# A change to a kernel

A Trainium2 kernel in Tile. Each change is traced through the code before it is run; then its result is given, and at the end why.

## The inputs

From the reference program:

~~~python
D_MODEL = 1024
BATCH = 1
SEQ = 512
DEPTH = 1
N_MEM = 256
A_HEADS = 4
A_HEAD_DIM = 64
A_V_DIM = 2 * A_HEAD_DIM
B_GROUPS = ((128, 1), (512, 4), (2048, 16))
B_HEADS_PER_GROUP = 4
B_HEAD_DIM = 128
C_HEADS = 4
C_HEAD_DIM = 128
N_BRANCHES = 3
BRANCH_WIDTH = 512
D_FF = -(-8 * D_MODEL // (3 * 256)) * 256
Q_BLOCK = 128
EPS = 1e-6
ALIBI_MAX_BIAS = 8.0
A_QK_COLS = A_HEADS * 2 * A_HEAD_DIM
A_V_COLS = A_HEADS * A_V_DIM
B_COLS = len(B_GROUPS) * B_HEADS_PER_GROUP * B_HEAD_DIM
C_Q_COLS = C_HEADS * C_HEAD_DIM
IN_SIZES = (A_QK_COLS, A_QK_COLS, A_V_COLS, B_COLS, B_COLS, B_COLS, C_Q_COLS)
D_IN = sum(IN_SIZES)
DEPTH_2 = 2
CHUNK = 64
D_MIX = D_MODEL
D_A = D_MIX // 2
D_B = D_MIX - D_A
HGRN_KDIM = 128
HGRN_HEADS = D_A // HGRN_KDIM
HGRN_VDIM = D_A // HGRN_HEADS
POOL_WINDOWS = (2, 4, 8, 16)
POOL_GROUPS = len(POOL_WINDOWS)
POOL_CH = D_B // POOL_GROUPS
D_IN_2 = 4 * D_A + D_B
D_FF_2 = ((8 * D_MODEL // 3) + 127) // 128 * 128
XA_HEADS = 4
def setup_inputs(seed=0):
    out = dict(first_inputs(seed))
    for name, value in second_inputs(seed + 1).items():
        if name != "x":
            out[name + "_2"] = value
    return out
def setup_inputs(seed=0):
    import zlib
    import numpy as np
    out = dict(_drawn_inputs(seed))
    spreads = {}
    factors = {'b_gate': 8.0,
     'a_q_norm': 4.396,
     'a_k_norm': 4.758,
     'a_lambda_k1': 8.0,
     'a_lambda_q2': 8.0,
     'a_subln': 4.902,
     'b_q_norm': 8.0,
     'b_k_norm': 8.0,
     'mem_norm': 8.0,
     'c_q_norm': 8.0,
     'c_k_norm': 8.0,
     'norm_ffn': 2.847,
     'xa_norm_2': 5.387,
     'mem_norm_2': 3.686,
     'ffn2_norm_2': 4.833}
    for name, (base, spread) in spreads.items():
        noise = np.random.default_rng([zlib.crc32(name.encode()), seed]).standard_normal(out[name].shape)
        drawn = base * np.exp(spread * noise) if base else spread * noise
        out[name] = __import__('jax').numpy.asarray(drawn.astype(out[name].dtype))
    for name, factor in factors.items():
        out[name] = (out[name] * factor).astype(out[name].dtype)
    return out
~~~

## The kernel

This version passes the check below. Parts that the changes do not touch are left out, as marked.

~~~python
from contextlib import ExitStack
import numpy as np
import concourse.bass as bass
import concourse.tile as tile
from concourse import mybir
F32 = mybir.dt.float32
F32R = mybir.dt.float32r
U32 = mybir.dt.uint32
I32 = mybir.dt.int32
U8 = mybir.dt.uint8
AF = mybir.ActivationFunctionType
ALU = mybir.AluOpType
AX = mybir.AxisListType
T, D, F, M = 512, 1024, 2816, 256
FT = F // 128
EPS = 1e-6
NEG = -1.0e30
FGROUPS = ((0, 8), (8, 8), (16, 6))
POOLW = (2, 4, 8, 16)
COLS = [
    ("norm_mix", 8), ("mem_norm", 8), ("norm_ffn", 8), ("b_gate", 24),
    ("a_q_norm", 1), ("a_k_norm", 1), ("a_subln", 1), ("b_q_norm", 1), ("b_k_norm", 1),
# ... lines 23 to 27 left out
COL = {}
NCOL = 0
# ... lines 30 to 32 left out
def wstat(w):
    k, m = w.shape
    return np.ascontiguousarray(
        w.reshape(k // 128, 128, m // 128, 128).transpose(2, 1, 0, 3)
    ).reshape(m // 128, 128, k)
def wmov(w):
    k, m = w.shape
    return np.ascontiguousarray(w.reshape(k // 128, 128, m).transpose(1, 0, 2)).reshape(128, -1)
def layout(i):
    a = {}
    perm = np.arange(T).reshape(128, 4).T.reshape(-1)
    x = i["x"][0]
    a["x"] = np.ascontiguousarray(x[perm].T).reshape(8, 128, T)
    a["mem"] = np.ascontiguousarray(i["mem"][0].T).reshape(8, 128, M)
    a["mem2"] = np.ascontiguousarray(i["mem_2"][0].T).reshape(8, 128, M)
    cols = np.zeros((128, NCOL), np.float32)
    for n, w in COLS:
        v = np.asarray(i[n], np.float32).reshape(-1)
        if v.size == 64:
            v = np.concatenate([v, v])
        cols[:, COL[n]:COL[n] + w] = v.reshape(w, 128).T
    a["cols"] = cols
    w = i["w_in"][0]
    aq, ak, av, bq, bk, bv, cq = np.split(w, np.cumsum([512, 512, 512, 1536, 1536, 1536]).tolist(), axis=1)
    units = []
    for h in range(4):
        s = slice(h * 128, h * 128 + 128)
        units.append(wmov(np.concatenate([aq[:, s], ak[:, s], av[:, s]], 1)))
    for j in range(4):
        for g in range(3):
            s = slice(g * 512 + j * 128, g * 512 + j * 128 + 128)
            units.append(wmov(np.concatenate([bq[:, s], bk[:, s], bv[:, s]], 1)))
    a["units"] = np.stack(units)
    a["wcq"] = wmov(cq)
    wm = i["w_mem_kv"][0]
    a["wck"], a["wcv"] = wmov(wm[:, :512]), wmov(wm[:, 512:])
    a["wgate"] = wstat(i["w_gate"][0])
    a["wbranch"] = np.stack([wstat(i["w_branch"][0, g]) for g in range(3)])
    a["wout"] = wstat(i["w_out"][0])
    a["w1"] = np.stack([wstat(i["w_ffn_gate"][0])] + [wstat(i[f"ffn{n}_w1_2"][l]) for l in range(2) for n in (1, 2)])
    a["w3"] = np.stack([wstat(i["w_ffn_up"][0])] + [wstat(i[f"ffn{n}_w3_2"][l]) for l in range(2) for n in (1, 2)])
    a["w2"] = np.stack([wstat(i["w_ffn_down"][0])] + [wstat(i[f"ffn{n}_w2_2"][l]) for l in range(2) for n in (1, 2)])
    wi = i["w_in_2"]
    a["wmix"] = np.stack([wstat(np.concatenate([wi[l][:, :1024], wi[l][:, 1536:]], 1)) for l in range(2)])
    a["wmixi"] = np.stack([wmov(wi[l][:, 1024:1536]) for l in range(2)])
    a["wpool"] = np.ascontiguousarray(i["pool_w_2"].transpose(0, 2, 1, 3)).reshape(2, 128, 512)
    a["wout2"] = np.stack([wstat(i["w_out_2"][l]) for l in range(2)])
    a["xwq"] = np.stack([wstat(i["xa_wq_2"][l]) for l in range(2)])
    a["xwk"] = np.stack([wstat(i["xa_wkv_2"][l][:, :1024]) for l in range(2)])
    a["xwv"] = np.stack([np.stack([wmov(i["xa_wkv_2"][l][:, 1024 + 512 * c:1536 + 512 * c]) for c in range(2)]) for l in range(2)])
    a["xwo"] = np.stack([wstat(i["xa_wo_2"][l]) for l in range(2)])
    a.update(constants())
    return a
def constants():
    s = np.arange(128)
    tok = lambda r, ss: 4 * ss + r
    delta = np.arange(-3, 4)
    dist = np.abs(4 * (s[None, None, :] - s[:, None, None]) + delta[None, :, None]).astype(np.float32)
    dist = dist.reshape(128, 896)
    ba = np.zeros((4, 128, 896), np.float32)
    for h in range(4):
        ba[h] = -(np.float32(2.0 ** (-8.0 * (h + 1) / 4)) * dist)
    bb = np.zeros((4, 128, 896 + 256), np.float32)
    ds = np.abs(s[None, :] - s[:, None])
    sl = np.exp2(-8.0 * np.arange(1, 13, dtype=np.float32) / 12).astype(np.float32)
    for j in range(4):
        bb[j][:, :896] = np.where(dist <= 64, -(sl[j] * dist), np.float32(NEG))
        d4 = (4 * ds).astype(np.float32)
        bb[j][:, 896:1024] = np.where(ds <= 64, -(sl[4 + j] * d4), np.float32(NEG))
        bb[j][:, 1024:] = np.where(ds % 4 == 0, -(sl[8 + j] * d4), np.float32(NEG))
    mk = np.zeros((128, 7, 64), np.float32)
    for n in range(7):
        h = 1 << n
        t = np.arange(128).reshape(-1, 2 * h)[:, h:].reshape(-1)
        m = (s[:, None] // (2 * h) == t[None, :] // (2 * h)) & (s[:, None] % (2 * h) < h)
        mk[:, n] = m
    ci = np.zeros((128, 64), np.float32)
    for j, w in enumerate(POOLW):
        ci[:, j * 16:(j + 1) * 16] = (np.float32(1.0) / np.minimum(np.arange(1, 17), w).astype(np.float32))[None]
    return {
        "bias_a": ba, "bias_b": bb, "masks": mk.reshape(128, 448), "cinv": ci,
        "ident": np.eye(128, dtype=np.float32),
    }
class Job:
    def __init__(self, gen):
        self.gen, self.done, self.res = gen, False, None
    def step(self):
        try:
            return next(self.gen)
        except StopIteration as e:
            self.done, self.res = True, e.value
            return 0.0
class Jobs:
    def __init__(self, tc):
        self.tc, self.queue, self.late, self.tails = tc, [], [], []
        self.due = self.since = 0.0
    def add(self, gen):
        j = Job(gen)
        self.queue.append(j)
        return j
    def defer(self, after, gen):
        j = Job(gen)
        self.late.append([after, j])
        return j
    def step(self):
        if self.late and (self.late[0][0] <= 0 or not self.queue):
            j = self.late.pop(0)[1]
            while not j.done:
                j.step()
            return 0.0
        if not self.queue:
            return None
        j = self.queue[0]
        t = j.step()
        if j.done:
            self.queue.pop(0)
        for l in self.late:
            l[0] -= t
        return t
    def pump(self, us):
        self.due += us
        while self.due > 0:
            t = self.step()
            if t is None:
                self.due = 0.0
                return
            self.due -= t
    def need(self, *jobs):
        for j in jobs:
            while not j.done:
                self.step()
    def tail(self, gen):
        j = Job(gen)
        self.tails.append(j)
        return j
    def step_tails(self):
        if self.tails:
            with self.tc.high_priority(offset=TP):
                self.tails[0].step()
            if self.tails[0].done:
                self.tails.pop(0)
    def finish(self, scale=1.0):
        while self.tails:
            self.step_tails()
            self.pump(scale)
    def weave(self, gen, scale=1.0):
        while True:
            try:
                with self.tc.high_priority(offset=HP):
                    gap = next(gen)
            except StopIteration as e:
                return e.value
            self.since += gap
            if self.since >= 1.0:
                self.since = 0.0
                self.step_tails()
            self.pump(gap * scale)
class Builder:
    def __init__(self, ctx, tc, t, out, dbg=None, plan=None):
        self.tc, self.nc, self.t, self.out, self.dbg = tc, tc.nc, t, out, dbg or {}
        p = lambda name, bufs, **k: ctx.enter_context(tc.tile_pool(name=name, bufs=bufs, **k))
        PS = bass.MemoryType.PSUM
        self.const = p("const", 1)
        self.wpool = p("wpool", 3)
        self.s4 = p("s4", S4)
        self.wk = p("wk", 2)
        self.st = p("st", 4)
        self.jobs = Jobs(tc)
        self.plan, self.used, self.fetched = plan, [], []
        self.keep = p("dram", 1, space=bass.MemoryType.DRAM).tile([2, 8, 128, 512], F32, name="keep")
        self.pmm = p("pmm", NMM, space=PS)
        self.po = p("po", NPO, space=PS)
        self.ps = p("ps", NPS, space=PS)
    def pair(self, name):
        return self.s4.tile([128, 2, 512], F32R, tag="s4", name=name)
    def f4(self, name, shape=(128, 1024)):
        return self.s4.tile(list(shape), F32, tag="s4", name=name)
    def r4(self, name, shape=(128, 1024)):
        return self.s4.tile(list(shape), F32R, tag="s4", name=name)
    def zt(self, name):
        return self.wk.tile([128, 1024], F32, tag="z", name=name, bufs=NZ)
    def ptile(self, name, shape):
        return self.wk.tile(list(shape), F32R, tag="pt", name=name, bufs=NPT)
    def f2(self, name, n=512):
        return self.wk.tile([128, 528], F32, tag="f2", name=name, bufs=NF2)[:, :n]
    def stat(self, name, n=16):
        return self.st.tile([128, n], F32, tag="stat", name=name, bufs=16)
    def astat(self, name):
        return self.st.tile([128, 16], F32, tag="astat", name=name, bufs=8)
    def bank(self, name, n=512):
        return self.pmm.tile([128, n], F32, tag="mm", name=name)
    def sbank(self, name, n=512):
        return self.ps.tile([128, n], F32, tag="ps", name=name)
    def col(self, name, i=0):
        c = COL[name] + i
        return self.cols[:, c:c + 1]
    def split(self, hi, lo, src, scale=None):
        nc = self.nc
        if scale is None:
            nc.scalar.copy(hi, src)
            nc.vector.tensor_tensor(lo, src, hi.bitcast(F32), op=ALU.subtract)
        else:
            nc.scalar.activation(hi, src, AF.Copy, scale=scale)
            nc.vector.scalar_tensor_tensor(lo, src, scale, hi.bitcast(F32), op0=ALU.mult, op1=ALU.subtract)
    def mm3(self, out, ah, al, bh, bl, start, stop):
        mm = self.nc.tensor.matmul
        mm(out, ah, bh, start=start, stop=False)
        mm(out, ah, bl, start=False, stop=False)
        mm(out, al, bh, start=False, stop=stop)
    def wload(self, name, *idx, cols=None):
        key = (name, idx, cols)
        self.used.append(key)
        if self.plan is None:
            return self.wfetch(key)
        n = len(self.used)
        assert self.plan[n - 1] == key
        while len(self.fetched) < min(n + AHEAD, len(self.plan)):
            self.fetched.append(self.wfetch(self.plan[len(self.fetched)]))
        return self.fetched[n - 1]
    def wfetch(self, key):
        name, idx, cols = key
        src = self.t[name]
        for i in idx:
            src = src[i]
        if cols:
            src = src[:, cols[0]:cols[1]]
        n = src.shape[-1]
        raw = self.wpool.tile([128, 1024], F32, tag="wraw", name="wraw", bufs=WRAW)
        hi = self.wpool.tile([128, 1024], F32R, tag="whi", name="whi", bufs=WHL)
        lo = self.wpool.tile([128, 1024], F32R, tag="wlo", name="wlo", bufs=WHL)
        self.nc.sync.dma_start(out=raw[:, :n], in_=src)
        self.split(hi[:, :n], lo[:, :n], raw[:, :n])
        return hi, lo
    def rsqrt(self, y, v, n):
        nc = self.nc
        h = self.stat("rs_h")[:, :n]
        t = self.stat("rs_t")[:, :n]
        nc.vector.tensor_scalar(h, v, -0.5, None, op0=ALU.mult)
        nc.vector.tensor_scalar(y.bitcast(U32), v.bitcast(U32), 1, None, op0=ALU.logical_shift_right)
        nc.vector.tensor_scalar(y.bitcast(I32), y.bitcast(I32), -1, 0x5F3759DF, op0=ALU.mult, op1=ALU.add)
        for _ in range(3):
            nc.vector.tensor_tensor(t, y, y, op=ALU.mult)
            nc.vector.tensor_tensor(t, t, h, op=ALU.mult)
            nc.vector.scalar_tensor_tensor(y, t, 1.5, y, op0=ALU.add, op1=ALU.mult)
    def colsum_rsqrt(self, sq, nt, ones):
        ps = self.sbank("ms")
        self.colsum(ps, 0, sq, nt, ones)
        return self.mean_rsqrt(ps, nt)[:, :nt]
    def colsum(self, ps, c, sq, nt, ones):
        for b in range(nt):
            self.nc.tensor.matmul(ps[:, c + b:c + b + 1], sq[:, b * 128:(b + 1) * 128], ones, start=True, stop=True)
    def mean_rsqrt(self, ps, n):
        v = self.stat("ms_v")[:, :n]
        self.nc.vector.tensor_scalar(v, ps[:, :n], EPS, None, op0=ALU.add)
        r = self.st.tile([128, 8], F32, tag="rt", name="rt", bufs=6)
        self.rsqrt(r[:, :n], v, n)
        return r
    def bcast(self, r, nt):
        nc = self.nc
        ps = self.sbank("bc")
        for b in range(nt):
            nc.tensor.matmul(ps[:, b * 128:(b + 1) * 128], r[:, b:b + 1].to_broadcast([128, 128]), self.ident,
                             start=True, stop=True)
        o = self.wk.tile([128, 512], F32, tag="rb", name="rb", bufs=2)
        nc.scalar.copy(o[:, :nt * 128], ps[:, :nt * 128])
        return o
    def sumsq(self, xs, n, add=None):
        nc = self.nc
        add = add or nc.gpsimd
        acc = self.f2("acc", n)
        for k in range(8):
            if k == 0:
                nc.scalar.activation(acc, xs[k], AF.Square)
            else:
                s = self.f2("sq")[:, :n]
                nc.scalar.activation(s, xs[k], AF.Square)
                add.tensor_tensor(acc, acc, s, op=ALU.add)
        return acc
    def gained(self, xs, norm, off, n=512):
        hs = []
        if n == 512:
            for k in range(8):
                h = self.pair(f"h{k}")
                self.split(h[:, 0], h[:, 1], xs[k], self.col(norm, off + k))
                hs.append((h[:, 0], h[:, 1]))
        else:
            for k in range(0, 8, 2):
                h = self.s4.tile([128, 2, 2, n], F32R, tag="s4", name=f"m{k}")
                for e in range(2):
                    self.split(h[:, e, 0], h[:, e, 1], xs[k + e], self.col(norm, off + k + e))
                    hs.append((h[:, e, 0], h[:, e, 1]))
        return hs
    def prep(self, xs, norm, off=0):
        h = self.gained(xs, norm, off)
        r = self.colsum_rsqrt(self.sumsq(xs, 512), 4, self.onesD)
        return h, r, self.bcast(r, 4)
    def gemm_fm(self, out, w, hs, order=None, base=0, start=True, stop=True):
        order = order or range(len(hs))
        wh, wl = w
        for n, k in enumerate(order):
            s = slice((base + k) * 128, (base + k + 1) * 128)
            self.mm3(out, wh[:, s], wl[:, s], hs[k][0], hs[k][1],
                     start=start and n == 0, stop=stop and n == len(order) - 1)
    def gemm_steps(self, out, w, hs, order=None, **kw):
        order = list(order or range(len(hs)))
        for n, k in enumerate(order):
            if n:
                yield out.shape[-1] * 3 / 2400
            self.gemm_fm(out, w, hs, order=[k], start=n == 0, stop=n == len(order) - 1, **kw)
    def gemm_tm(self, outs, wsrc, n, hs):
        mm = self.nc.tensor.matmul
        step = 2
        for k0 in range(0, 8, step):
            wh, wl = self.wload(*wsrc, cols=(k0 * n, (k0 + step) * n))
            for tt, o in enumerate(outs):
                for k in range(k0, k0 + step):
                    c = slice((k - k0) * n, (k - k0 + 1) * n)
                    ts = slice(tt * 128, tt * 128 + 128)
                    mm(o, hs[k][0][:, ts], wh[:, c], start=k == 0, stop=False)
                    mm(o, hs[k][0][:, ts], wl[:, c], start=False, stop=False)
                    mm(o, hs[k][1][:, ts], wh[:, c], start=False, stop=k == 7)
                yield n * step * 3 / 2400
    def load_x(self):
        xs = self.xtiles("x")
        for k in range(8):
            self.nc.sync.dma_start(out=xs[k], in_=self.t["x"][k])
        return xs
    def xtiles(self, name):
        ts = [self.f4(name, (128, 2, 512)) for _ in range(4)]
        return [ts[k // 2][:, k % 2] for k in range(8)]
    def dump(self, name, aps):
        if name in self.dbg:
            for n, ap in enumerate(aps):
                self.nc.sync.dma_start(out=self.dbg[name][n], in_=ap)
    def setup(self):
        nc, t = self.nc, self.t
        c = self.const
        self.ident = c.tile([128, 128], F32, name="ident")
        self.cols = c.tile([128, NCOL], F32, name="cols")
        nc.scalar.dma_start(out=self.cols, in_=t["cols"])
        nc.scalar.dma_start(out=self.ident, in_=t["ident"])
        self.cinv = c.tile([128, 64], F32, name="cinv")
        self.masks = c.tile([128, 576], U8, name="masks")
        self.ones = c.tile([128, 128], F32, name="ones")
        nc.vector.memset(self.ones, 1.0)
        self.onesD = c.tile([128, 1], F32, name="onesD")
        nc.vector.memset(self.onesD, 1.0 / D)
        self.ones128 = c.tile([128, 1], F32, name="ones128")
        nc.vector.memset(self.ones128, 1.0 / 128)
        self.one = self.ones[:, 0:1]
        d = c.tile([128, 48], F32, name="derived")
        self.gqa, self.gsub, self.gqb, self.gqc, self.nlam = (d[:, n:n + 1] for n in range(5))
        nc.vector.tensor_scalar(self.gqa, self.col("a_q_norm"), 64 ** -0.5, None, op0=ALU.mult)
        nc.vector.tensor_scalar(self.gsub, self.col("a_subln"), 0.8, None, op0=ALU.mult)
        nc.vector.tensor_scalar(self.gqb, self.col("b_q_norm"), 128 ** -0.5, None, op0=ALU.mult)
        nc.vector.tensor_scalar(self.gqc, self.col("c_q_norm"), 128 ** -0.5, None, op0=ALU.mult)
        self.bgh = c.tile([128, 24], F32, name="bgh")
        b = COL["b_gate"]
        nc.vector.tensor_scalar(self.bgh, self.cols[:, b:b + 24], 0.5, None, op0=ALU.mult)
        self.hnh = c.tile([128, 8], F32, name="hnh")
        b = COL["hgrn_norm_2"]
        nc.vector.tensor_scalar(self.hnh, self.cols[:, b:b + 8], 0.5, None, op0=ALU.mult)
        self.d = d
    def setup_lam(self):
        nc, d = self.nc, self.d
        l = COL["a_lambda_q1"]
        pr = d[:64, 8:10]
        nc.vector.tensor_tensor(pr[:, 0:1], self.cols[:64, l:l + 1], self.cols[:64, l + 1:l + 2], op=ALU.mult)
        nc.vector.tensor_tensor(pr[:, 1:2], self.cols[:64, l + 2:l + 3], self.cols[:64, l + 3:l + 4], op=ALU.mult)
        ps = self.sbank("lam")
        nc.tensor.matmul(ps[:, :2], self.ones[:64], pr, start=True, stop=True)
        nc.scalar.activation(d[:, 10:12], ps[:, :2], AF.Exp)
        nc.vector.tensor_scalar(self.nlam, d[:, 10:11], d[:, 11:12], 0.2, op0=ALU.subtract, op1=ALU.add)
        nc.vector.tensor_scalar(self.nlam, self.nlam, -1.0, None, op0=ALU.mult)
    def setup_lb(self):
        nc = self.nc
        nc.scalar.dma_start(out=self.cinv, in_=self.t["cinv"])
        mk = self.f2("mk", 448)
        nc.scalar.dma_start(out=mk, in_=self.t["masks"])
        nc.vector.tensor_copy(self.masks[:, :448], mk)
        nc.vector.tensor_copy(self.masks[:, 448:], self.ident)
        c = self.const.tile([128, 12, 4], F32, name="lbt")
        l = COL["lb_logits_2"]
        a0, a1 = self.cols[:, l:l + 4], self.cols[:, l + 4:l + 8]
        mx, e0, e1, s, r, lb, om, ln1, ln2, g, df, w = (c[:, n] for n in range(12))
        tt, ts, act = nc.vector.tensor_tensor, nc.vector.tensor_scalar, nc.scalar.activation
        tt(mx, a0, a1, op=ALU.max)
        tt(e0, a0, mx, op=ALU.subtract)
        tt(e1, a1, mx, op=ALU.subtract)
        act(e0, e0, AF.Exp)
        act(e1, e1, AF.Exp)
        tt(s, e0, e1, op=ALU.add)
        nc.vector.reciprocal(r, s)
        tt(e0, e0, r, op=ALU.mult)
        tt(e1, e1, r, op=ALU.mult)
        tt(lb, e0, e1, op=ALU.add)
        tt(lb, lb, e0, op=ALU.subtract)
        ts(om, lb, -1.0, 1.0, op0=ALU.mult, op1=ALU.add)
        for src, dst in ((lb, ln1), (om, ln2)):
            ts(g, src, 0.0, NEG, op0=ALU.is_le, op1=ALU.mult)
            ts(w, src, 2.0 ** -60, None, op0=ALU.max)
            act(dst, w, AF.Ln)
            tt(dst, dst, g, op=ALU.add)
        tt(df, ln2, ln1, op=ALU.subtract)
        self.om, self.lnlb, self.lnom, self.lndf = om, ln1, ln2, df
    def ffn(self, xs, idx, norm, off, rscale):
        nc = self.nc
        h, _, rb = self.prep(xs, norm, off)
        for f0, nf in FGROUPS:
            g = []
            for f in range(f0, f0 + nf):
                pg, pu = self.bank("pg"), self.bank("pu")
                self.gemm_fm(pg, self.wload("w1", idx, f), h)
                self.gemm_fm(pu, self.wload("w3", idx, f), h)
                tg, s, tu, pr = self.f2("tg"), self.f2("sg"), self.f2("tu"), self.f2("pr")
                nc.vector.tensor_tensor(tg, pg, rb, op=ALU.mult)
                nc.scalar.activation(s, tg, AF.Silu)
                nc.vector.tensor_tensor(tu, pu, rb, op=ALU.mult)
                nc.gpsimd.tensor_tensor(pr, s, tu, op=ALU.mult)
                gp = self.pair("g")
                self.split(gp[:, 0], gp[:, 1], pr)
                g.append((gp[:, 0], gp[:, 1]))
            for d in range(8):
                p = self.bank("pd")
                self.gemm_fm(p, self.wload("w2", idx, d, cols=(f0 * 128, (f0 + nf) * 128)), g)
                nc.vector.scalar_tensor_tensor(xs[d], p, rscale, xs[d], op0=ALU.mult, op1=ALU.add)
    def headnorm(self, R, nseg, w):
        nc = self.nc
        sq = self.f4("sqr")
        n = nseg * w
        nc.gpsimd.tensor_tensor(sq[:, :n], R, R, op=ALU.mult)
        v = self.stat("hn_v")[:, :nseg]
        nc.vector.tensor_reduce(v, sq[:, :n].rearrange("p (a b) -> p a b", a=nseg), axis=AX.X, op=ALU.add)
        nc.vector.tensor_scalar(v, v, 1.0 / w, EPS, op0=ALU.mult, op1=ALU.add)
        f = self.stat("hn_f")[:, :nseg]
        self.rsqrt(f, v, nseg)
        r3 = R.rearrange("p (a b) -> p a b", a=nseg)
        nc.vector.tensor_tensor(r3, r3, f[:, :, None].to_broadcast([128, nseg, w]), op=ALU.mult)
    def unit(self, u, h, r, gq, gk, seg, whole=False):
        nc = self.nc
        b = [self.bank("pu", 384) for _ in range(4)]
        yield from self.gemm_tm(b, ("units", u), 384, h)
        R = self.f4("R", (128, 4, 256))
        v = self.wk.tile([128, 512], F32, tag="vf", name="vf", bufs=NVF) if whole else self.pair("v")
# ... lines 477 to 503 left out
    def unit_res(self, job):
        self.jobs.need(job)
        late, v = job.res
        self.jobs.need(late)
        return late.res[0], late.res[1], v
# ... lines 509 to 529 left out
    def staged(self, n, *stages):
        for t in range(n + len(stages) - 1):
            for i in range(len(stages) - 1, -1, -1):
                if 0 <= t - i < n:
                    yield stages[i](t - i)
    def attn_a(self, hd, u):
# ... lines 536 to 539 left out
        po = self.po.tile([128, 512], F32, tag="po", name="po")
# ... lines 541 to 561 left out
        def turn(r):
            z = zs.pop(r)
            if r % 2 == 0:
                pts[r // 2] = self.ptile("pt", (128, 2, 4, 256))
            pt, c = pts[r // 2], slice(r % 2 * 128, r % 2 * 128 + 128)
            tr = self.sbank("tr")
            for kt in range(4):
                ks = slice(kt * 128, kt * 128 + 128)
                nc.tensor.transpose(tr[:, ks], z[:, ks], self.ident)
            self.split(pt[:, 0, :, c], pt[:, 1, :, c], tr.rearrange("p (a b) -> p a b", a=4))
            return 1.0
        def pv(r):
            if r % 2 == 0:
                return 0.0
            qs = slice((r - 1) * 128, (r + 1) * 128)
            pt = pts.pop(r // 2)
            for kt in range(4):
                ks = slice(kt * 128, kt * 128 + 128)
                self.mm3(po[:, qs], v[:, 0, ks], v[:, 1, ks], pt[:, 0, kt], pt[:, 1, kt], kt == 0, kt == 3)
            return 1.0
        yield from self.staged(4, scores, turn, pv)
        return self.jobs.tail(self.unit_rms_fm([po], "oa", [self.gsub]))
    def attn_b(self, j, us):
        nc = self.nc
# ... lines 586 to 589 left out
        po = self.po.tile([128, 512], F32, tag="po", name="po")
# ... lines 591 to 611 left out
        def turn(r):
# ... lines 613 to 616 left out
            p2 = p2s[r] = self.wk.tile([128, 256], F32, tag="pt2", name="pt2", bufs=3)
# ... lines 618 to 640 left out
        yield from self.staged(4, scores, turn, pv)
        o = self.pair("ob")
        self.split(o[:, 0], o[:, 1], po)
        return o[:, 0], o[:, 1]
    def attn_mem(self, score, pvs, sc=None):
# ... lines 646 to 669 left out
        def tail():
# ... lines 671 to 678 left out
            for vt in pvs:
                po = self.po.tile([128, 512], F32, tag="po", name="po")
                for mt in range(2):
                    self.mm3(po, vt[mt][0], vt[mt][1], pt[:, 0, mt], pt[:, 1, mt], mt == 0, mt == 1)
                o = self.pair("om")
                self.split(o[:, 0], o[:, 1], po)
                outs.append((o[:, 0], o[:, 1]))
            return outs
        return self.jobs.tail(tail())
    def load_mem(self, src):
        ms = []
        for k in range(0, 8, 4):
            m = self.f4("mem", (128, 4, 256))
            for e in range(4):
                self.nc.sync.dma_start(out=m[:, e], in_=src[k + e])
                ms.append(m[:, e])
        return ms
    def gate_pre(self, g, d, h, rb, th):
        pg = self.bank("pg")
        wg = self.wload("wgate", g * 8 + d)
        yield from self.gemm_steps(pg, wg, h)
        tg = self.f2("tg")
        self.nc.vector.tensor_tensor(tg, pg, rb, op=ALU.mult)
        self.nc.scalar.activation(th, tg, AF.Tanh, bias=self.bgh[:, g * 8 + d:g * 8 + d + 1], scale=0.5)
        yield 0.64
# ... lines 704 to 718 left out
    def block1(self):
# ... lines 720 to 727 left out
        K = self.f4("K", (128, 2, 512))
# ... lines 729 to 756 left out
        for e in range(2):
            R = self.f4("Rq", (128, 2, 512))
# ... lines 759 to 767 left out
        def attn_c(i):
# ... lines 769 to 775 left out
            def score(out, qt):
                qs = slice(qt * 128, qt * 128 + 128)
                self.mm3(out, cq[:, 0, qs], cq[:, 1, qs], kp[:, 0, ko:ko + 256], kp[:, 1, ko:ko + 256], True, True)
            vs = slice(i * 128, i * 128 + 128)
            return (yield from self.attn_mem(score, [[(v[:, 0, vs], v[:, 1, vs]) for v in cv]]))
        oc, oa, ob = [], [], []
        jc = [J.weave(attn_c(i), GC) for i in range(4)]
        acc = [self.f4("acc", (128, 2, 512)) for _ in range(4)]
# ... lines 784 to 786 left out
        for n in range(4):
# ... lines 788 to 796 left out
            gates(2, 2 * n + 1, oc, True)
            oa.append(J.weave(self.attn_a(n, u), GA))
        ubs[2] = unit_b(2)
        ths, ga, pre = [], iter(range(8)), iter(range(8))
        def th_next():
            d = next(pre)
            if d % 2 == 0:
                self.tp = self.f4("th", (128, 2, 512))
            ths.append(self.tp[:, d % 2])
            J.add(self.gate_pre(1, d, h, rb, ths[d]))
        for j in range(4):
            if j == 0:
                J.finish(GA)
                oa = [a.res[0] for a in oa]
            for _ in range((3, 2, 3, 0)[j]):
                gates(0, next(ga), oa, False)
            if j == 3:
                th_next()
# ... lines 815 to 819 left out
            else:
                for _ in range(4):
                    th_next()
            ob.append(J.weave(self.attn_b(j, us), GB))
        self.dump("oa", [a[0].bitcast(F32) for a in oa])
        self.dump("ob", [a[0].bitcast(F32) for a in ob])
        self.dump("oc", [a[0].bitcast(F32) for a in oc])
        ah = []
        for d in range(8):
            J.need(gates(1, d, ob, False, ths[d] if d < len(ths) else None))
            p = self.pair("ah")
            self.split(p[:, 0], p[:, 1], acc[d // 2][:, d % 2])
# ... lines 832 to 842 left out
    def mix(self, xs, l):
# ... lines 844 to 848 left out
        Q = [self.f4("Q") for _ in range(2)]
        Z = [self.f4("Z") for _ in range(2)]
        P = [None, None]
# ... lines 852 to 856 left out
        L = [self.f4("L") for _ in range(2)]
        K = [self.f4("K") for _ in range(2)]
# ... lines 859 to 866 left out
        P = Z
        for e in range(2):
            act(K[e], K[e], AF.Exp, scale=-1.0)
        if l == 1:
# ... lines 871 to 876 left out
            for e, c, s, n in hs:
                nc.vector.tensor_scalar(P[e][:, s], P[e][:, s], self.lnom[:, n:n + 1], self.lnlb[:, n:n + 1],
                                        op0=ALU.add, op1=ALU.max)
                nc.vector.tensor_scalar(K[e][:, s], K[e][:, s], self.om[:, n:n + 1], None, op0=ALU.mult)
            for e in range(2):
                tt(P[e], P[e], L[e], op=ALU.add)
        J = self.jobs
        V, G, ob = [None] * 2, [None] * 2, [None] * 4
        def values():
            b = [self.bank("pi") for _ in range(4)]
            yield from self.gemm_tm(b, ("wmixi", l), 512, h)
            for n in range(4):
                if n % 2 == 0:
                    V[n // 2] = self.f4("V", (128, 2, 512))
                nc.scalar.mul(V[n // 2][:, n % 2], b[n], r[:, n:n + 1])
        def gate(m):
            if m % 2 == 0:
                G[m // 2] = self.f4("G")
            p = self.bank("pg")
            wg = self.wload("wmix", l, 8 + m)
            yield from self.gemm_steps(p, wg, h)
            tg, th = self.f2("tg"), self.f2("th")
            tt(tg, p, rb, op=ALU.mult)
            act(th, tg, AF.Tanh, scale=0.5)
            stt(G[m // 2][:, (m % 2) * 512:(m % 2 + 1) * 512], th, 1.0, tg, op0=ALU.add, op1=ALU.mult)
            yield 0.64
# ... lines 903 to 906 left out
        def pool(j):
# ... lines 908 to 928 left out
            def late():
                p = self.bank("pp")
                ws = slice(j * 128, j * 128 + 128)
                self.mm3(p, wp[:, 0, ws], wp[:, 1, ws], yp[:, 0], yp[:, 1], True, True)
                o = self.pair("ob")
                self.split(o[:, 0], o[:, 1], p, self.col("pool_scale_2", l * 4 + j))
                ob[j] = (o[:, 0], o[:, 1])
                yield 0.7
            return J.defer(8.0, late())
# ... lines 938 to 946 left out
        jkv = J.add(self.mem_kv(l, jm))
        oa = []
        for e in range(2):
            oa.append(J.weave(self.hgrn(e, Q[e], K[e], P[e], V, G, l, jv, jg), GH))
        return oa, ob, jkv
    def mix_out(self, oa, ob, l):
        nc, J = self.nc, self.jobs
        pre = []
        def begin():
            for d in range(NPRE):
                p, w = self.bank("pd"), self.wload("wout2", l, d)
                pre.append((p, w))
                for c in range(0, 4, 2):
                    self.gemm_fm(p, w, [None] * 4 + ob, order=(4 + c, 5 + c), start=c == 0, stop=False)
                    yield 1.3
        J.add(begin())
        J.finish(GF)
        J.need(*J.queue)
        o = [a for j in oa for a in j.res] + ob
        xs = self.xtiles("x")
        for d in range(8):
# ... lines 968 to 979 left out
    def hgrn(self, e, q, k, P, V, Gs, l, jv, jg):
        nc = self.nc
        act, tt = nc.scalar.activation, nc.vector.tensor_tensor
        S = self.f4("S")
        nc.gpsimd.memset(S, 0.0)
        AT = self.zt("AT").rearrange("p (a b) -> p a b", a=8)
# ... lines 986 to 998 left out
        def halves(a, hs):
            v = a.rearrange("p (g c) -> p g c", c=2 * hs)
            return v[:, :, :hs], v[:, :, hs:]
        X = self.f4("X1", (128, 1, 512)), self.f4("X2", (128, 2, 512))
        for n in range(9):
# ... lines 1004 to 1017 left out
            if n < 8:
                G_ = 1024 // (2 * hs)
                nc.gpsimd.tensor_tensor(Sl, Sl, Pr[:, :, hs - 1:hs].to_broadcast([128, G_, hs]), op=ALU.add)
                tt(Pr, Pr, Pl[:, :, hs - 1:hs].to_broadcast([128, G_, hs]), op=ALU.add)
            ps = self.sbank("lv")
            if n < 7:
                for b in range(8):
                    c = slice(b * 64, b * 64 + 64)
                    mm(ps[:, c], ks[:, b * 128:b * 128 + 128], eq[:, c])
                    yield 1 / 8
                at = AT.rearrange("p a (g c) -> p a g c", c=2 * hs)[:, :, :, hs:]
                mk = self.masks[:, None, n * 64:(n + 1) * 64].to_broadcast([128, 8, 64])
                nc.vector.copy_predicated(at, mk.rearrange("p a (g c) -> p a g c", c=hs),
                                          ps.rearrange("p (a g c) -> p a g c", a=8, c=hs))
            elif n == 7:
                for b in range(4):
                    s = slice(b * 128, b * 128 + 128)
                    mm(ps[:, s], ek[:, s], eq[:, s])
                    yield 1 / 4
                nc.scalar.copy(X[0][:, 0], ps)
            else:
                for c in range(2):
                    if c:
                        ps = self.sbank("lv")
                    for b in range(2):
                        s, ts = slice(c * 256 + b * 128, c * 256 + b * 128 + 128), slice(c * 256, c * 256 + 256)
                        mm(ps[:, b * 256:(b + 1) * 256], ek[:, s], eq[:, ts])
                        yield 1 / 4
                    nc.scalar.copy(X[1][:, c], ps)
        def tail():
            self.jobs.need(jv)
            pos = [self.po.tile([128, 512], F32, tag="po", name="po"), self.sbank("po1")]
            for c, po in enumerate(pos):
                vs = slice((2 * e + c) * 128, (2 * e + c + 1) * 128)
                for b in range(4):
                    bs = slice(b * 128, b * 128 + 128)
                    x1 = slice((2 * c + b // 2) * 128, (2 * c + b // 2 + 1) * 128)
                    src = [(b, AT[:, 4 * c + b])]
                    if b % 2:
                        src.append((b - 1, X[0][:, 0, x1]))
                    if b >= 2:
                        for n in range(2):
                            src.append((n, X[1][:, c, n * 256 + (b - 2) * 128:n * 256 + (b - 1) * 128]))
                    for n, (sb, a) in enumerate(src):
                        nc.tensor.matmul(po[:, bs], V[sb // 2][:, sb % 2, vs], a, start=n == 0, stop=n == len(src) - 1)
            n = l * 4 + 2 * e
            self.jobs.need(*jg[2 * e:2 * e + 2])
            return (yield from self.unit_rms_fm(pos, "oh", [self.hnh[:, n + c:n + c + 1] for c in range(2)],
                                                [Gs[e][:, c * 512:(c + 1) * 512] for c in range(2)]))
        return self.jobs.tail(tail())
    def mem_stats(self):
        nc = self.nc
        mem = self.load_mem(self.t["mem2"])
        r = self.colsum_rsqrt(self.sumsq(mem, M), 2, self.onesD)
        self.rm2 = self.const.tile([128, 2], F32, name="rm2")
        nc.vector.tensor_copy(self.rm2, r[:, :2])
        self.rmb2 = self.const.tile([128, 256], F32, name="rmb2")
        nc.vector.tensor_copy(self.rmb2, self.bcast(r, 2)[:, :256])
    def mem_prep(self, l):
        mem = self.load_mem(self.t["mem2"])
        yield 0.0
        return self.gained(mem, "mem_norm_2", l * 8, M)
    def mem_kv(self, l, jm):
        nc, t = self.nc, self.t
        mg = jm.res
        ks = []
        for m in range(8):
            if m % 2 == 0:
                kp = self.pair("xk")
            p = self.bank("pk", 256)
            wk = self.wload("xwk", l, m)
            yield from self.gemm_steps(p, wk, mg)
            tk = self.f2("tk", 256)
            nc.vector.tensor_tensor(tk, p, self.rmb2, op=ALU.mult)
            c = slice((m % 2) * 256, (m % 2) * 256 + 256)
            self.split(kp[:, 0, c], kp[:, 1, c], tk)
            ks.append((kp[:, 0, c], kp[:, 1, c]))
            yield 0.32
        vs = [[None, None], [None, None]]
        for c in range(2):
            b = [self.bank("pv") for _ in range(2)]
            yield from self.gemm_tm(b, ("xwv", l, c), 512, mg)
            for mt in range(2):
                v = self.pair("xv")
                self.split(v[:, 0], v[:, 1], b[mt], self.rm2[:, mt:mt + 1])
                vs[mt][c] = v
        return ks, vs
    def xattn(self, xs, kv, l):
        nc, t = self.nc, self.t
        ks, vs = kv
        h = self.gained(xs, "xa_norm_2", l * 8)
        r = self.colsum_rsqrt(self.sumsq(xs, 512), 4, self.onesD)
        sc = self.st.tile([128, 4], F32, tag="sc", name="sc", bufs=2)
        nc.vector.tensor_scalar(sc, r, 1.0 / 16, None, op0=ALU.mult)
        J = self.jobs
        def query(m):
            p = self.bank("pq")
            wq = self.wload("xwq", l, m)
            yield from self.gemm_steps(p, wq, h)
            q = self.pair("xq")
            self.split(q[:, 0], q[:, 1], p)
            yield 0.64
            return q
        jq = [J.add(query(m)) for m in range(8)]
        J.pump(15.0)
        os = []
        for i in range(4):
            J.need(*jq[2 * i:2 * i + 2])
            qs = [j.res for j in jq[2 * i:2 * i + 2]]
            def score(out, qt, qs=qs, i=i):
                s = slice(qt * 128, qt * 128 + 128)
                for c in range(2):
                    self.mm3(out, qs[c][:, 0, s], qs[c][:, 1, s], ks[2 * i + c][0], ks[2 * i + c][1], c == 0, c == 1)
            pvs = []
            for c in range(2):
                o = slice((i % 2) * 256 + c * 128, (i % 2) * 256 + c * 128 + 128)
                pvs.append([(vs[mt][i // 2][:, 0, o], vs[mt][i // 2][:, 1, o]) for mt in range(2)])
            os.append(J.weave(self.attn_mem(score, pvs, sc), GX))
        J.finish()
        os = [o for j in os for o in j.res]
        for d in range(8):
            p = self.bank("pd")
            self.gemm_fm(p, self.wload("xwo", l, d), os)
            nc.vector.tensor_tensor(xs[d], p, xs[d], op=ALU.add)
    def final(self, xs):
        nc = self.nc
        r = self.colsum_rsqrt(self.sumsq(xs, 512), 4, self.onesD)
        rb = self.bcast(r, 4)
        for k in range(8):
            y = self.f2("y")
            nc.vector.scalar_tensor_tensor(y, xs[k], self.col("final_norm_2", k), rb, op0=ALU.mult, op1=ALU.mult)
            nc.sync.dma_start(out=self.out[k], in_=y)
    def run(self, phases="all"):
        self.setup()
        if phases in ("all", "b1"):
            xs = self.block1()
        else:
            xs = self.load_x()
        self.setup_lb()
        self.mem_stats()
        self.dump("x1", xs)
        if phases == "b1":
            return self.final(xs)
        self.ffn(xs, 0, "norm_ffn", 0, 1.0)
        self.dump("x2", xs)
        if phases == "ffn":
            return self.final(xs)
        for l in range(2):
            self.ffn(xs, 1 + 2 * l, "ffn1_norm_2", l * 8, 0.5)
            self.dump(f"f1_{l}", xs)
            oa, ob, jkv = self.mix(xs, l)
            xs = self.mix_out(oa, ob, l)
            self.dump(f"mix_{l}", xs)
            self.xattn(xs, jkv.res, l)
            self.dump(f"xa_{l}", xs)
            self.ffn(xs, 2 + 2 * l, "ffn2_norm_2", l * 8, 0.5)
            self.dump(f"f2_{l}", xs)
        self.final(xs)
S4 = 27
NVF = 4
NZ = 3
NPT = 2
NF2 = 7
WRAW = 3
WHL = 3
AHEAD = 3
NMM, NPS, NPO = 4, 3, 1
TL = True
JM = 7
HP, TP = 0, 0
NPRE, GF = 3, 2.0
H0, H1 = 1.0, 1.0
GA, GB, GC, GH, GX = 3, 3.5, 1.5, 5, 2.5
class Planned(Exception):
    pass
def build(nc, arrays, phases="all", dbg=()):
    import concourse.bacc as bacc
    def trace(nc, plan):
        t = {}
        for n, a in arrays.items():
            t[n] = nc.dram_tensor(f"in_{n}_dram", a.shape, mybir.dt.from_np(a.dtype), kind="ExternalInput").ap()
        out = nc.dram_tensor("out_0_dram", (8, 128, T), F32, kind="ExternalOutput").ap()
        dt = {n: nc.dram_tensor(f"dbg_{n}", (k, 128, T), F32, kind="ExternalOutput").ap() for n, k in dbg}
        with tile.TileContext(nc, schedule_with_timeline_sim=TL) as tc, ExitStack() as ctx:
            b = Builder(ctx, tc, t, out, dt, plan)
            b.run(phases)
            if plan is None:
                raise Planned(b.used)
    try:
        trace(bacc.Bacc("TRN2", target_bir_lowering=False, num_devices=1), None)
    except Planned as e:
        plan = e.args[0]
    trace(nc, plan)
def kernel(**inputs):
    import concourse.bacc as bacc
    from concourse.bass_utils import run_bass_kernel_spmd
    arrays = layout({k: np.asarray(v) for k, v in inputs.items()})
    nc = bacc.Bacc("TRN2", target_bir_lowering=False, num_devices=1)
    build(nc, arrays)
    res = run_bass_kernel_spmd(nc, [{f"in_{n}_dram": a for n, a in arrays.items()}], core_ids=[0])
    o = res.results[0]["out_0_dram"]
    return np.ascontiguousarray(o.reshape(D, T).T).reshape(1, T, D)
~~~

## The check

Each version is built for the chip and then run in the instruction-level simulator with its race detector on. The run must end, and the outputs must be finite and agree with the reference within bounds. A version can fail by a data race, a semaphore race, a deadlock, NaN or inf, wrong values, a read of memory that it has not written, or a refusal by the build. The simulator fills memory that was never written with NaN and refuses most reads of bytes that still belong to an earlier tile. Tile gives a tile its slot at its first write; tiles of one tag take their slots in the order in which the code first writes them, while other ready work may be reordered; a deadlock over slots is found when the kernel is built.

## Change 1, to the kernel above

~~~diff
--- before.py
+++ after.py
@@ -194,7 +194,7 @@
         PS = bass.MemoryType.PSUM
         self.const = p("const", 1)
         self.wpool = p("wpool", 3)
-        self.s4 = p("s4", S4)
+        self.s4 = p("s4", 1)
         self.wk = p("wk", 2)
         self.st = p("st", 4)
         self.jobs = Jobs(tc)
@@ -204,11 +204,12 @@
         self.po = p("po", NPO, space=PS)
         self.ps = p("ps", NPS, space=PS)
     def pair(self, name):
-        return self.s4.tile([128, 2, 512], F32R, tag="s4", name=name)
+        return self.slot(name, (128, 2, 512), F32R)
+    def slot(self, name, shape, dtype):
+        tag = TAGS.get(name, "s4")
+        return self.s4.tile(list(shape), dtype, tag=tag, name=name, bufs=SLOTS[tag])
     def f4(self, name, shape=(128, 1024)):
-        return self.s4.tile(list(shape), F32, tag="s4", name=name)
-    def r4(self, name, shape=(128, 1024)):
-        return self.s4.tile(list(shape), F32R, tag="s4", name=name)
+        return self.slot(name, shape, F32)
     def zt(self, name):
         return self.wk.tile([128, 1024], F32, tag="z", name=name, bufs=NZ)
     def ptile(self, name, shape):
@@ -317,7 +318,7 @@
                 hs.append((h[:, 0], h[:, 1]))
         else:
             for k in range(0, 8, 2):
-                h = self.s4.tile([128, 2, 2, n], F32R, tag="s4", name=f"m{k}")
+                h = self.slot(f"m{k}", (128, 2, 2, n), F32R)
                 for e in range(2):
                     self.split(h[:, e, 0], h[:, e, 1], xs[k + e], self.col(norm, off + k + e))
                     hs.append((h[:, e, 0], h[:, e, 1]))
@@ -1173,11 +1174,13 @@
             self.ffn(xs, 2 + 2 * l, "ffn2_norm_2", l * 8, 0.5)
             self.dump(f"f2_{l}", xs)
         self.final(xs)
-S4 = 27
-NVF = 4
+S4, SO, SR = 19, 8, 3
+SLOTS = {"s4": S4, "o": SO, "r": SR}
+TAGS = dict.fromkeys(("oa", "ob", "om", "oh", "g"), "o") | dict.fromkeys(("R", "sqr", "xq"), "r")
+NVF = 3
 NZ = 3
-NPT = 2
-NF2 = 7
+NPT = 1
+NF2 = 6
 WRAW = 3
 WHL = 3
 AHEAD = 3
~~~

### Trace

1. The hunks, in order.
 - `self.s4 = p("s4", 1)`: the pool default becomes 1; counts now come from `bufs=SLOTS[tag]`.
 - `pair`, `slot`, `f4`: each 4 KiB tile takes its tag from `TAGS.get(name, "s4")`. `r4` is removed.
 - `gained`: the `m{k}` tiles go through `slot`, same shape and dtype.
 - Constants: tag `s4` falls from 27 to 19; `o` has 8, `r` has 3. `oa, ob, om, oh, g` go to `o`; `R, sqr, xq` go to `r`. NVF goes 4 to 3, NPT 2 to 1, NF2 7 to 6.

2. Do names and shapes still resolve? `slot(name, shape, dtype)` is called with three arguments in `pair`, `f4` and `gained`. Shapes are (128,2,512), (128,1024), (128,4,256) and (128,2,2,256): all 1024 four-byte elements, 4096 bytes per partition. `SLOTS` has a key for every value of `TAGS`. `SLOTS` and `TAGS` are read only when a Builder method runs, after the module is loaded. No printed line calls `r4`. Nothing changes dtype or engine operands.

3. Does SBUF grow past its limit? The three tags hold 30 x 4096 = 122880 bytes against 27 x 4096 = 110592, so +12288. `vf` loses one [128,512] F32 tile, -2048. `pt` loses one (128,2,4,256) tile, -8192 by the printed shape. `f2` loses one [128,528] tile, -2112. The net is -64 bytes, so the total does not rise.

4. Is one `pt` enough in `attn_a`? `staged(4, scores, turn, pv)` runs the last stage first. t=1: turn(0) writes pt 0. t=2: pv(0) returns 0.0, then turn(1) fills the second half. t=3: pv(1) pops and reads pt 0, and then turn(2) creates pt 1. t=5: pv(3) reads pt 1. Reads of pt 0 precede the first write of pt 1, so one slot costs overlap only. The place where `attn_mem` creates its pt is left out.

5. Is tag `o` large enough?
 - ffn: FGROUPS gives 8, 8 and 6 `g` tiles; the `pd` loop of each group reads them before the next group writes. Eight fit.
 - mix: `late` makes 4 `ob`, and `unit_rms_fm(pos, "oh", ...)` takes two banks for each e, so 4 `oh` by its arguments. Eight fit.
 - xattn: 4 heads with two entries of `pvs` give 8 `om`. Eight fit; the preceding `oh` and `ob` are read in mix_out.
 - block1: 4 `om` + 4 `oa` + 4 `ob` = 12. The ninth needs an `om` released, after its `gates(2, ...)` reads. Those are called before `unit_b(2)`; the body of `gates` is left out, so this is not settled further.

6. Does tag `r` with 3 slots lock in xattn? One query takes 8 yields of 512*3/2400 = 0.64, or 5.12; `J.pump(15.0)` therefore reaches xq 2's split at 15.36. xq m waits for xq m-3, whose reader is head (m-3)//2. That head needs no query beyond m-2, which is earlier. xq 3 waits on head 0, xq 5 on head 1, xq 7 on head 2. No cycle arises in this tag.

7. Now `s4` with 19. In ffn: `xs` is 4 tiles, `h` is 8 pairs, `g` is elsewhere: 12. That fits, and the next ffn's `h` can follow as the old ones go.

8. Next, `s4` at the entry to xattn. `mem_kv` is called through `jkv = J.add(self.mem_kv(l, jm))`:
 - `if m % 2 == 0: kp = self.pair("xk")` over m = 0..7: 4 tiles.
 - `v = self.pair("xv")` for c in 2 and mt in 2: 4 tiles.
 Neither name is in `TAGS`, so both are `s4`. `J.need(*J.queue)` in mix_out completes them, and `jkv.res` is passed to xattn.
 mix_out then makes `xs = self.xtiles("x")`: `for _ in range(4)`, 4 more `s4` tiles. Running total: 12.

9. xattn begins `h = self.gained(xs, "xa_norm_2", l * 8)`. With n == 512 it makes `self.pair(f"h{k}")` for k = 0..7, names h0 to h7, all `s4`. 12 + 8 = 20 against 19 slots. h0 to h6 take slots 13 to 19; h7 has none unless an earlier tile is released first. Can any be?
 - The x tiles are read and written by `nc.vector.tensor_tensor(xs[d], p, xs[d], op=ALU.add)` at the end, where p comes from `os`.
 - The xk pairs are read by `score` through `ks[2 * i + c]`, i = 0..3, c = 0..1, so every pair has a reader there; each such matmul also takes `qs[c]`, an xq.
 - The xv pairs are read through `vs[mt][i // 2]` by the product with pt, which comes from the scores.
 - h0 to h6 are read by `gemm_steps(p, wq, h)` of every query m = 0..7, so h0 is released only after query 7's k = 0 matmul.

10. Could query 7 issue that matmul before h7 exists? Each query holds `self.bank("pq")`, tag `mm`, NMM = 4. Queries 0 to 3 can accumulate k = 0..6 and then stop at k = 7, which reads h7. Their banks are released only after the split into xq, which reads the completed sum. Query 4 gets no bank, so query 7 never starts. h0 stays held.

11. Could the held count be less than 20 through some older tile or a different order? Older tiles that are still live would only add to it. The xk, xv and x tiles are first written before h7 in code order, and tiles of one tag keep that order. The sum of squares over `xs` releases nothing, since `xs` is still to be updated. In the passing constants the same 20 tiles stood in 27 slots, leaving 7 for the xq and om tiles in turn; moving `xq` and `om` out does not bring the other 20 down to 19.

12. The cycle: h7 waits for a slot; every slot's release waits for a finished query or a later reader of one; every query waits for h7. Reordering ready work does not break it, and it occurs in layer l = 0. Earlier places with left-out lines (block1, mix) could lock sooner, with the same kind of failure. Space closes in step 3, and no step found a refused operand or unwritten read. The forecast is a deadlock over `s4` slots in xattn, certain on every schedule and found when the kernel is built.

Verdict before the run: it deadlocks (chance of passing: 3 in 100).

### Result

The version deadlocked.

~~~text
DeadlockException: Deadlock detected!
Tile h7_13597 (needed by I-13598, InstActivation from kernel.py::236) is waiting for a slot of tag 's4' of pool 's4' (bufs=19); all of that tag's slots are held by h0_13576, h1_13579, h2_13582, h3_13585, h4_13588, h5_13591, h6_13594, x_13357, x_13358, x_13359, x_13360, xk_12593, xk_12710, xk_12832, xk_12921, xv_13119, xv_13122, xv_13247, xv_13250.
Tile whi_13649 (needed by I-13652, InstTensorCopy from kernel.py::233) is waiting for a slot of tag 'whi' (without tag= or offset=, a tile's tag is its name) of pool 'wpool' (bufs=3); all of that tag's slots are held by whi_13478, whi_13512, whi_13546.
Tile wraw_13772 (needed by I-13775, InstDMACopy from kernel.py::264) is waiting for a slot of tag 'wraw' (without tag= or offset=, a tile's tag is its name) of pool 'wpool' (bufs=3); all of that tag's slots are held by wraw_13648, wraw_13682, wraw_13716.
If the tiles on a line above must be live at the same time, raise bufs= for their tag or give some of them another tag.
  line 1219, in kernel: build(nc, arrays)
  line 1213, in build: trace(nc, plan)
  line 1204, in trace: with tile.TileContext(nc, schedule_with_timeline_sim=TL) as tc, ExitStack() as ctx:
~~~

## Trying a fix

Step 9 found it: h7_13597 waits while the seven h, four x, four xk and four xv tiles hold all 19 slots. A repair must place this twentieth tile without more SBUF; tag `o` is idle at that point, so h6 and h7 of `xattn` alone can borrow it.

~~~diff
--- before.py
+++ after.py
@@ -310,9 +310,9 @@
                 add.tensor_tensor(acc, acc, s, op=ALU.add)
         return acc
-    def gained(self, xs, norm, off, n=512):
+    def gained(self, xs, norm, off, n=512, name="h"):
         hs = []
         if n == 512:
             for k in range(8):
-                h = self.pair(f"h{k}")
+                h = self.pair(f"{name}{k}")
                 self.split(h[:, 0], h[:, 1], xs[k], self.col(norm, off + k))
                 hs.append((h[:, 0], h[:, 1]))
@@ -1107,5 +1107,5 @@
         nc, t = self.nc, self.t
         ks, vs = kv
-        h = self.gained(xs, "xa_norm_2", l * 8)
+        h = self.gained(xs, "xa_norm_2", l * 8, name="xh")
         r = self.colsum_rsqrt(self.sumsq(xs, 512), 4, self.onesD)
         sc = self.st.tile([128, 4], F32, tag="sc", name="sc", bufs=2)
@@ -1177,5 +1177,5 @@
 S4, SO, SR = 19, 8, 3
 SLOTS = {"s4": S4, "o": SO, "r": SR}
-TAGS = dict.fromkeys(("oa", "ob", "om", "oh", "g"), "o") | dict.fromkeys(("R", "sqr", "xq"), "r")
+TAGS = dict.fromkeys(("oa", "ob", "om", "oh", "g", "xh6", "xh7"), "o") | dict.fromkeys(("R", "sqr", "xq"), "r")
 NVF = 3
 NZ = 3
~~~

Tag `s4` then holds 18 of 19 slots in `xattn`, and SBUF does not grow. In `o`, xh6 and xh7 leave six slots for the om tiles of heads 0 to 2; head 3 waits for query 7's matmuls, which need no om of head 3. The `ffn` names keep their tags, so eight g still fit. The main risk is layer 1 of `mix`, partly left out, whose `l == 1` branch keeps L live longer. Chance of passing: 80 in 100.

The patched version passed the check.

The run confirms that `xattn` and layer 1 build and run with 19 slots of `s4`; it was not run on a chip. The patch cures the fault for the check. It gives up two `o` slots there, so xh6 likely waits for the last `oh` or `ob` reads of `mix_out`. That "tag `o` is idle" and the L risk lean on left-out lines.

## Why change 1 failed

The rule comes from the message: a tile waits for a free slot of its own tag, whatever stands free in other tags. So the 30 slots in all do not count, only those of `s4`. The same lines stand in the passing kernel, where `S4 = 27` had room for all 20 and left seven for the `xq` and `om` tiles in turn.

On a chip. The build stops while the instructions are being ordered, so no program exists and nothing reaches a chip.

The trace in hindsight. The forecast was right. Steps 8 and 9 decided it.

Step 10 is false in "Queries 0 to 3 can accumulate k = 0..6": `WHL = 3`, and each query keeps its weights until its k = 7 matmul, so query 3 stops for want of weights before the PSUM limit that the step named. The conclusion stands.

Step 5 left block1's `o` tag open, resting on the left-out `gates`; step 12 left block1 and mix open. The pass of the patched version, with `SO` still 8 and `S4` still 19, settles both. It also bears out step 6 on three `r` slots.

Step 2 is false in "all 1024 four-byte elements": `self.f4("X1", (128, 1, 512))` in `hgrn` has 512. It takes an `s4` slot, which is sized to the largest tile of its tag, so no count changes.

To carry over. When a shared tag is split into smaller ones, count for each tile the earlier tiles of its tag that cannot be released before it is written; with the tile itself they must fit in the new `bufs` of that tag. A tile every job reads stays held until the last job has read it, while a live tile whose last reader does not depend on the waiting tile can still make room.
